# A change to a kernel

A Trainium2 kernel in Tile for eight cores. Each change is traced through the code before it is run; then its result is given, and at the end why.

## The inputs

From the reference program:

~~~python
D_MODEL = 1024
BATCH = 1
SEQ = 512
DEPTH = 2
GRID_W = 64
CTX_LEN = 256
N_DIFF_HEADS = 6
DIFF_HEAD_DIM = 64
DIFF_V_DIM = 2 * DIFF_HEAD_DIM
N_FOURIER_GROUPS = 4
FOURIER_GROUP_DIM = 64
ATTN_QK_W = N_DIFF_HEADS * 2 * DIFF_HEAD_DIM
ATTN_V_W = N_DIFF_HEADS * DIFF_V_DIM
FOURIER_W = N_FOURIER_GROUPS * FOURIER_GROUP_DIM
EVEN_IN_W = 2 * ATTN_QK_W + ATTN_V_W + FOURIER_W
EVEN_MIX_W = ATTN_V_W + FOURIER_W
CONV_K = 3
N_EXPERTS = 16
EC_CAPACITY_FACTOR = 2
D_EXPERT = 1024
ROPE_BASE = 10000.0
Q_BLOCK = 128
EPS = 1e-6
N_EVEN = (DEPTH + 1) // 2
N_ODD = DEPTH // 2
kernel_name = 'hybrid_diffattn_fourier_shortconv_ecmoe_dit'
_drawn_inputs = setup_float32
def setup_float32(seed: int = 0) -> dict:
    key = jax.random.key(0)
    ks = jax.random.split(key, 24)
    def nrm(k, shape, s):
        return jax.random.normal(k, shape, jnp.float32) * s
    D = D_MODEL
    return {
        'x': nrm(ks[0], (BATCH, SEQ, D), 1.0),
        'c': nrm(ks[1], (BATCH, D), 1.0),
        'ctx': nrm(ks[2], (BATCH, CTX_LEN, D), 1.0),
        'c_ctx': nrm(ks[3], (D,), 1.0),
        'ada_w': nrm(ks[4], (DEPTH, D, 6 * D), 0.5 * D ** -0.5),
        'ada_b': nrm(ks[5], (DEPTH, 6 * D), 0.02),
        'norm_mix': 1.0 + nrm(ks[6], (DEPTH, D), 0.02),
        'norm_ffn': 1.0 + nrm(ks[7], (DEPTH, D), 0.02),
        'attn_w_in': nrm(ks[8], (N_EVEN, D, EVEN_IN_W), D ** -0.5),
        'attn_q_norm': 1.0 + nrm(ks[9], (N_EVEN, DIFF_HEAD_DIM), 0.02),
        'attn_k_norm': 1.0 + nrm(ks[10], (N_EVEN, DIFF_HEAD_DIM), 0.02),
        'lam_q1': nrm(ks[11], (N_EVEN, DIFF_HEAD_DIM), 0.1),
        'lam_k1': nrm(ks[12], (N_EVEN, DIFF_HEAD_DIM), 0.1),
        'lam_q2': nrm(ks[13], (N_EVEN, DIFF_HEAD_DIM), 0.1),
        'lam_k2': nrm(ks[14], (N_EVEN, DIFF_HEAD_DIM), 0.1),
        'attn_subln': 1.0 + nrm(ks[15], (N_EVEN, DIFF_V_DIM), 0.02),
        'attn_w_out': nrm(ks[16], (N_EVEN, EVEN_MIX_W, D), EVEN_MIX_W ** -0.5),
        'conv_w_in': nrm(ks[17], (N_ODD, D, 3 * D), D ** -0.5),
        'conv_w': nrm(ks[18], (N_ODD, CONV_K, D), CONV_K ** -0.5),
        'conv_w_out': nrm(ks[19], (N_ODD, D, D), D ** -0.5),
        'router_w': nrm(ks[20], (DEPTH, D, N_EXPERTS), D ** -0.5),
        'moe_w_gate': nrm(ks[21], (DEPTH, N_EXPERTS, D, D_EXPERT), D ** -0.5),
        'moe_w_up': nrm(ks[22], (DEPTH, N_EXPERTS, D, D_EXPERT), D ** -0.5),
        'moe_w_down': nrm(ks[23], (DEPTH, N_EXPERTS, D_EXPERT, D), D_EXPERT ** -0.5),
    }
def setup_float32(seed=0):
    import zlib
    import numpy as np
    out = dict(_drawn_inputs(seed))
    spreads = {}
    factors = {'norm_mix': 4.19,
     'norm_ffn': 6.275,
     'attn_q_norm': 8.0,
     'attn_k_norm': 8.0,
     'lam_k1': 6.627,
     'lam_q2': 7.221,
     'lam_k2': 8.0,
     'attn_subln': 8.0}
    for name, (base, spread) in spreads.items():
        noise = np.random.default_rng([zlib.crc32(name.encode()), seed]).standard_normal(out[name].shape)
        drawn = base * np.exp(spread * noise) if base else spread * noise
        out[name] = __import__('jax').numpy.asarray(drawn.astype(out[name].dtype))
    for name, factor in factors.items():
        out[name] = (out[name] * factor).astype(out[name].dtype)
    return out
def setup_inputs():
    return {k: jnp.asarray(v).astype(jnp.bfloat16) for k, v in setup_float32(0).items()}
~~~

## The kernel

This version passes the check below. Parts that the changes do not touch are left out, as marked.

~~~python
import numpy as np
from concourse import mybir
import concourse.bass as bass
F = mybir.dt
ACT = mybir.ActivationFunctionType
ALU = mybir.AluOpType
AX = mybir.AxisListType
GROUPS = [list(range(8))]
EPS = 1e-6
def input_shard_spec():
    a = ("core_a", "core_b", "hbm")
    return {
# ... lines 13 to 19 left out
def _tables():
    p = np.arange(128)
    block = (p[:, None] // 64 == p[None, :] // 64).astype(np.float32)
    inv = 10000.0 ** (-np.arange(16, dtype=np.float32) / 16)
    d = p % 64
    f = inv[d % 16]
    isrow = (d < 32).astype(np.float32)
    sign = np.where((p % 32) < 16, -1.0, 1.0).astype(np.float32)
    r8 = np.arange(8, dtype=np.float32)
    c64 = np.arange(64, dtype=np.float32)
    cr = np.cos(f[:, None] * r8) * isrow[:, None]
    cc = np.cos(f[:, None] * c64) * (1 - isrow)[:, None]
    sr = np.sin(f[:, None] * r8) * (isrow * sign)[:, None]
    sc = np.sin(f[:, None] * c64) * ((1 - isrow) * sign)[:, None]
    sel2 = np.stack([(p < 64), (p >= 64)], 1).astype(np.float32)
    iota = np.broadcast_to(np.arange(64, dtype=np.float32), (128, 64))
    masks = np.stack([p == 3, p == 1], 1).astype(np.float32)
    c32 = np.concatenate([block, cr, cc, sr, sc, sel2, iota, masks], 1).astype(np.float32)
    t = np.arange(512)
    ang = 2 * np.pi * ((t[:, None] * t[None, :]) % 512) / 512
    dft = np.concatenate([np.cos(ang), np.sin(ang)], 1).astype(np.float16)
    dft = dft.reshape(4, 128, 1024).transpose(1, 0, 2)
    k = np.arange(64)
    a64 = 2 * np.pi * ((k[:, None] * k[None, :]) % 64) / 64
    t64 = np.zeros((8, 64, 64), np.float16)
    for r in range(8):
        j = (r % 2) * 32 + np.arange(32)
        t64[r, :, :32] = np.cos(a64[:, j])
        t64[r, :, 32:] = -np.sin(a64[:, j])
    tok = 4 * p[:, None] + np.arange(4)[None, :]
    oth = (4 * np.arange(128)[None, :] + np.arange(4)[:, None]).reshape(-1)
    import ml_dtypes
    tb = np.where(oth[None, None, :] < tok[:, :, None], -1e-37, 1e-37).astype(ml_dtypes.bfloat16)
    return c32, np.ascontiguousarray(dft), t64, tb
def kernel(tc, ins, outs):
# ... lines 55 to 58 left out
    dft_d = nc.inline_tensor(dft_np, name="cstdft")
    tb_d = nc.inline_tensor(tb_np, name="csttb")
    t64_d = nc.inline_tensor(t64_np, name="cstt64")
    NC32 = c32_np.shape[1]
    V, S, P, T, Q = nc.vector, nc.scalar, nc.gpsimd, nc.tensor, nc.sync
    pid = nc.partition_id()
    es = contextlib.ExitStack()
    with es:
# ... lines 67 to 74 stand in the diff
            if prev is not None:
                tc.add_manual_dep(inst.ins, prev, mybir.DependencyInfo(mybir.DependencyClass.NoSync, mybir.DependencyReason.DATA))
            last[q] = inst.ins.name
            return inst
        def ld(out, in_):
            return chained("q", Q.dma_start(out=out, in_=in_))
        def sml(shape, dt, name):
            return ps.tile(shape, dt, name=name, tag="sml", bufs=2)
        def busy(n, get=big):
            w = get([128, 512], F.float32, "busy")
            for _ in range(n):
                chained("pe", T.matmul(w[:], lhsT=ones_h[:], rhs=ones_h[:, 0:1].to_broadcast([128, 512]), start=True, stop=True, skip_group_check=True))
# ... lines 87 to 91 left out
        def col(ap, shape):
            return ap.unsqueeze(2).to_broadcast(shape)
# ... lines 94 to 96 left out
        ident_b = cp.tile([128, 128], F.bfloat16, name="ident_b")
# ... lines 98 to 108 left out
        at = tc.sbuf_pool(name="attn", bufs=1)
        A = at.__enter__()
        xs = A.tile([128, 6, 1024], F.bfloat16, name="xs", tag="T1")
# ... lines 112 to 114 left out
        wf = A.tile([128, 8, 64], F.bfloat16, name="wf")
        t64 = A.tile([64, 64], F.float16, name="t64")
        xo = cp.tile([64, 1024], F.bfloat16, name="xo", tag="x2a")
# ... lines 118 to 121 left out
        sel2 = c32[:, o0 + 144:o0 + 146]
# ... lines 123 to 125 left out
        epsc = cp.tile([128, 1], F.float32, name="epsc")
        V.memset(epsc[:], EPS)
        idf = A.tile([128, 128], F.float32, name="idf", tag="nhi")
# ... lines 129 to 131 left out
        V.tensor_scalar(ident_b[:], idf[:], 0.0, None, op0=ALU.is_equal)
# ... lines 133 to 136 left out
        ones_h = cp.tile([128, 128], F.float16, name="ones_h")
        V.memset(ones_h[:], 1.0)
        onesr = cp.tile([1, 128], F.float32, name="onesr")
        V.memset(onesr[:], 1.0)
        epsw = cp.tile([4, 128], F.bfloat16, name="epsw")
        V.memset(epsw[:], 64 * EPS / 3)
        prm_ps = sml([128, 64], F.bfloat16, "prm_ps")
        T.transpose(prm_ps[:, 0:32], rows[:], ident_b[0:32, 0:32])
        prm = cp.tile([128, 64], F.float32, name="prm")
        cvec, nmix, nffn = prm[:, 0:16], prm[:, 16:32], prm[:, 32:48]
        gq, gk, subl = prm[:, 48:49], prm[:, 49:50], prm[:, 50:51]
# ... lines 148 to 150 left out
        S.activation(sl[:], cvec, ACT.Exp, scale=-1.0)
# ... lines 152 to 162 left out
        def ada_k(ad, l, wt, nv, mm, ks):
            for k in ks:
                for j in range(6):
                    mm(ad[:, j], lhsT=wt[:, k, j * 128:(j + 1) * 128], rhs=cv[:, 0:2 * nv, k], start=(k == 0 and j == 0), stop=False, skip_group_check=True)
            if ks[-1] == 7:
                for j in range(6):
                    mm(ad[:, j], lhsT=adab[0:1, l, j * 128:(j + 1) * 128], rhs=bsel[:, 0:2 * nv], start=False, stop=True, skip_group_check=True)
        def ada_sum(ad, l, nv):
            adl = cp.tile([128, 6, nv], F.float32, name=f"adl{l}")
            return adl, V.tensor_reduce(adl[:], ad.rearrange("p j (v h) -> p j v h", h=2), op=ALU.add, axis=AX.X)
# ... lines 173 to 176 left out
        adps = sml([128, 6, 4], F.float32, "ad")
        ada_k(adps[:], 0, adaw, 2, T.matmul, range(8))
        adl0, _ = ada_sum(adps[:], 0, 2)
# ... lines 180 to 193 left out
        ld(wf[:], wsrc[:, :, bass.ds((pid // 2) * 64 + 2304, 64)])
# ... lines 195 to 197 left out
        for n, nm in enumerate(["lam_q1", "lam_q2", "lam_k1", "lam_k2"]):
            ld(lamv[:, n], ins[nm][:])
        ld(xo[:], ins["x"][0, bass.ds(pid * 64, 64), :])
        dft = cp.tile([128, 4, 1024], F.float16, name="dft", tag="adaw")
        ld(dft[:], dft_d[:])
# ... lines 203 to 228 left out
        def pe(*a_, **k_):
            return chained("pe", T.matmul(*a_, **k_))
        def act(*a_, **k_):
            return chained("act", S.activation(*a_, **k_))
        def affine(src, l, c_sh, v, nm, which, mul=1.0):
            a = cp.tile([128, 8], F.float32, name=nm)
            V.tensor_scalar(a[:], chunk(src, c_sh + 1, v), 1.0, mul, op0=ALU.add, op1=ALU.mult)
            V.tensor_mul(a[:], a[:], which[:, l * 8:(l + 1) * 8])
            return a
        ssq = A.tile([128, 6], F.float32, name="ssq")
        rsx = A.tile([128, 6], F.float32, name="rsx")
        nrx = A.tile([128, 6], F.float32, name="nrx")
        junk = s3[:, 1536:2560]
        xT = cp.tile([128, 8, 768], F.bfloat16, name="xT", tag="T2")
        nrow4 = A.tile([4, 768], F.bfloat16, name="nrow4")
        n2row = A.tile([4, 768], F.bfloat16, name="n2row")
        sh4 = A.tile([128, 2, 8, 4], F.bfloat16, name="sh4")
        whi = A.tile([128, 8, 384], F.bfloat16, name="whi", tag="T4")
        wlo = A.tile([128, 8, 384], F.bfloat16, name="wlo", tag="T5")
        wvx = A.tile([128, 8, 192], F.float16, name="wvx")
        wvc = A.tile([128, 8, 128], F.float16, name="wvc")
        t1_ = s2[:, 0:2560].rearrange("p (a b) -> p a b", a=2)
        qk, sq = t1_[:, 0], t1_[:, 1]
        srow4 = A.tile([4, 832], F.bfloat16, name="srow4")
        shi = A.tile([4, 832], F.bfloat16, name="shi")
        rkf = s3[:, 0:1536].rearrange("p (a b) -> p a b", a=2)
# ... lines 255 to 264 stand in the diff
        v16 = A.tile([128, 6, 128], F.float16, name="v16")
        z16 = A.tile([128, 4, 64], F.float16, name="z16")
        kp = big([128, 1024], F.float32, "kp")
        swp = big([128, 1024], F.float32, "swp")
        qs = big([128, 1024], F.float32, "qs")
        qp, ssk = qs[:, 0:512], qs[:, 512:1024]
        def xt(i):
            tp = sml([128, 8, 128], F.bfloat16, "tp")
            for k in range(8):
                chained("pe", T.transpose(tp[:, k], xs[:, i, k * 128:(k + 1) * 128], ident_b[:]))
            chained("dve", V.tensor_copy(xT[:, :, i * 128:(i + 1) * 128], tp[:]))
        def square(i):
            act(junk, xs[:, i], ACT.Square, accum_out=ssq[:, i:i + 1])
        def norms(a, b):
            act(ssq[:, a:b], ssq[:, a:b], ACT.Ln, scale=1.0 / 1024, bias=epsc[:])
            act(nrx[:, a:b], ssq[:, a:b], ACT.Exp, scale=0.5)
        nr4 = A.tile([128, 6, 4], F.bfloat16, name="nr4")
        def norm_rows(a, b):
            chained("dve", V.tensor_scalar(nr4[:, a:b], col(nrx[:, a:b], [128, b - a, 4]), -1.0, None, op0=ALU.mult))
            chained("dve", V.scalar_tensor_tensor(nr4[:, a:b, 3], nrx[:, a:b], -1.0, nr4[:, a:b, 0], op0=ALU.mult, op1=ALU.subtract))
            nps = sml([4, (b - a) * 128], F.float32, "nps")
            for i in range(a, b):
                pe(nps[:, (i - a) * 128:(i - a + 1) * 128], lhsT=nr4[:, i], rhs=ident_b[:], start=True, stop=True)
            return nps
        def norm_out(nps, a, b):
            n = slice(a * 128, b * 128)
            chained("dve", V.tensor_copy(nrow4[:, n], nps[:]))
        def norm_sq(nps, a, b):
            act(n2row[:, a * 128:b * 128], nps[:], ACT.Square)
        def wmul(eng, q, tmp, src, a):
            for h in range(2):
                k = slice(4 * h, 4 * h + 4)
                chained(q, eng.tensor_tensor(tmp[:, k], src[:, k], col(a[:, k], [128, 4, 128]), op=ALU.mult))
        def whi_(tmp, c, h):
            k = slice(4 * h, 4 * h + 4)
            chained("act", S.copy(whi[:, k, c:c + 128], tmp[:, k]))
        def wlo_(eng, q, tmp, c):
            for h in range(2):
                k = slice(4 * h, 4 * h + 4)
                chained(q, eng.tensor_tensor(wlo[:, k, c:c + 128], tmp[:, k], whi[:, k, c:c + 128], op=ALU.subtract))
        def proj(dst, w, n0, n, wc, first):
            for k in range(8):
                pe(dst, lhsT=w[:, k, wc:wc + 128], rhs=xT[:, k, n0:n0 + n], start=(first and k == 0), stop=False)
        def shift(dst, n0, n, s0):
            pe(dst, lhsT=srow4[:, s0:s0 + 128], rhs=nrow4[:, n0:n0 + n], start=False, stop=True)
        def srows(v, o, w0, w1):
            for k in range(8):
                pe(swp[0:4, o:o + w1 - w0], lhsT=sh4[:, v, k], rhs=win[:, k, w0:w1], start=(k == 0), stop=(k == 7))
# ... lines 313 to 321 stand in the diff
        def dve(i_):
            return chained("dve", i_)
        def pool(i_):
            return chained("pool", i_)
        busy(6, sml)
        for i in range(2):
            xt(i)
            square(i)
        busy(2, sml)
# ... lines 331 to 338 left out
        for v in range(2):
            dve(V.tensor_copy(sh4[:, v], col(chunk(ad0, 0, v), [128, 8, 4])))
            dve(V.tensor_sub(sh4[:, v, :, 2], chunk(ad0, 0, v), sh4[:, v, :, 0]))
# ... lines 342 to 345 left out
        proj(kp[:, 0:512], whi, 0, 512, 0, True)
# ... lines 347 to 351 left out
        srows_out(128, 256, swp[0:4, 128:256])
        norm_sq(nps0, 0, 4)
        proj(kp[:, 0:512], wlo, 0, 512, 0, False)
        shift(kp[:, 0:512], 0, 512, 128)
        pool(P.tensor_tensor(cosT, col(cr, [128, 8, 64]), cc_.unsqueeze(1).to_broadcast([128, 8, 64]), op=ALU.add))
        pool(P.tensor_tensor(sinT, col(sr, [128, 8, 64]), sc_.unsqueeze(1).to_broadcast([128, 8, 64]), op=ALU.add))
        prm_p2 = sml([128, 32], F.bfloat16, "prm_p2")
        chained("pe", T.transpose(prm_p2[:], rows2[:], ident_b[0:32, 0:32]))
        dve(V.tensor_copy(prm[:, 32:54], prm_p2[:, 0:22]))
        lm = cp.tile([1, 2, 64], F.float32, name="lm")
        ls = cp.tile([1, 2], F.float32, name="ls")
        subl8 = cp.tile([128, 1], F.float32, name="subl8")
        neglam = cp.tile([128, 1], F.float32, name="neglam")
        dve(V.tensor_scalar(subl8[:], subl, 0.8, None, op0=ALU.mult))
        dve(V.tensor_mul(lm[:], lamv[:, 0:2], lamv[:, 2:4]))
        dve(V.tensor_reduce(ls[:], lm[:], op=ALU.add, axis=AX.X))
        whi_(wtmp[1], 256, 0)
        whi_(wtmp[1], 256, 1)
        xt(4)
        xt(5)
        whi_(wtmp[0], 128, 0)
        act(sq[:, 0:512], kp[:, 0:512], ACT.Square)
        whi_(wtmp[0], 128, 1)
        wlo_(V, "dve", wtmp[0], 128)
# ... lines 376 to 382 stand in the diff
        def rope(a, dst, tmp):
            pool(P.tensor_mul(dst, qk[:, a:a + 512], cosf))
            dve(V.stream_shuffle(tmp, qk[:, a:a + 512], shuf))
            dve(V.tensor_mul(tmp, tmp, sinf))
            return lambda: dve(V.tensor_add(dst, dst, tmp))
        add_k = rope(0, kf[:, 0:512], rt[:, 0])
        wlo_(V, "dve", wtmp[1], 256)
        dve(V.tensor_sub(ls[:, 0:1], ls[:, 1:2], ls[:, 0:1]))
        dve(V.tensor_scalar_add(ls[:, 0:1], ls[:, 0:1], -0.2))
        srows_out(0, 128, swp[0:4, 0:128])
        srows_out(512, 640, swp[0:4, 512:640])
        square(5)
        norms(4, 6)
        proj(qp, wlo, 0, 512, 128, False)
        shift(qp, 0, 512, 0)
        nps1 = norm_rows(4, 6)
        pool(P.tensor_tensor(wvx[:, :, 0:128], win[:, :, 256:384], col(ax[:], [128, 8, 128]), op=ALU.mult))
        pool(P.tensor_tensor(wvx[:, :, 128:192], wf[:], col(ax[:], [128, 8, 64]), op=ALU.mult))
        pool(P.tensor_tensor(wvc[:], win[:, :, 256:384], col(ac[:], [128, 8, 128]), op=ALU.mult))
# ... lines 402 to 418 stand in the diff
        def v_proj(h, js=(0, 1)):
            w, s0, n = (wvx, 256, 192) if h < 2 else (wvc, 640, 128)
            if js[0] == 0:
                vps[h] = sml([128, 2, 192], F.float32, "vp")
            vp = vps[h]
            for j in js:
                i = 2 * h + j
# ... lines 426 to 458 stand in the diff
                chained("act", S.mul(v16[:, i], vps[h][:, j, 0:128], rsx[:, i:i + 1]))
                if h < 2:
                    chained("act", S.mul(f16[:, i], vps[h][:, j, 128:192], rsx[:, i:i + 1]))
        def z_mid():
            ftp = sml([64, 512], F.float16, "ftp")
            for i in range(4):
                chained("pe", T.transpose(ftp[:, i * 128:(i + 1) * 128], f16[:, i], ident_h[:]))
            dve(V.tensor_copy(fT[:], ftp[:]))
        def z_out():
            zp = sml([128, 4, 64], F.float32, "zp")
# ... lines 469 to 476 stand in the diff
        for n in range(2):
            ld(adaw1[:, 4 * n:4 * n + 4], asrc1[:, 4 * n:4 * n + 4])
        load_moe(0, 1, WN[1], range(4), wp)
        wc = cp.tile([128, 8, 384], F.bfloat16, name="wc", tag="T3")
        csrc = ins["conv_w_in"][0].rearrange("(k p) f -> p k f", p=128)
        for n in range(3):
            ld(wc[:, :, n * 128:(n + 1) * 128], csrc[:, :, bass.ds(pid * 128 + n * 1024, 128)])
        tb = cp.tile([128, 4, 512], F.bfloat16, name="tb")
        ld(tb[:], tb_d[:])
        oT = cp.tile([128, 512], F.float16, name="oT")
# ... lines 487 to 513 stand in the diff
            chained("dve", V.reciprocal(sm[:], sm[:]))
            for m in range(2):
                d0 = (2 * i + m) % 4 * 128
                dgs[i, m] = t2_[:, 6, d0:d0 + 128]
                if m == 0:
                    chained("dve", V.tensor_scalar(dgs[i, m], ident_h[:], sm[:, 0:1], None, op0=ALU.mult))
                else:
# ... lines 521 to 586 stand in the diff
                ada1(range(4))
# ... lines 588 to 595 stand in the diff
                act_exp(i + 1, 1)
            if i > 0:
                dve_o(i - 1)
            if i < 2:
# ... lines 600 to 620 stand in the diff
        exchange([
            (oTr[:], oT[:], dict(rearrange="R p (S t) -> S p R t"), oTr[:]),
            (yFr[:], yF[:], dict(rearrange="R (p u) (S t) -> S (R p) u t", sizes=dict(u=2)), yFr[:]),
        ], [oTr, yFr])
        late["ad1"] = ada_ex(1, adl1, 1)
        wr32 = cp.tile([128, 2, 8, 16], F.float32, name="wr32")
        def affine_c(src, l, c_sh, nm, which):
            a_ = cp.tile([128, 8], F.float32, name=nm)
# ... lines 629 to 631 left out
        def router_prep(l, ad, nm):
            af = affine_c(ad, l, 3, "af" + nm, nffn)
            aw = cp.tile([128, 8, 16], F.float32, name="aw" + nm, tag="aw")
            dve(V.tensor_mul(aw[:], wr32[:, l], col(af[:], [128, 8, 16])))
            awp = cp.tile([128, 8, 32], F.float16, name="awp" + nm)
            dve(V.tensor_copy(awp[:, :, 0:16], aw[:]))
            dve(V.tensor_sub(awp[:, :, 16:32], aw[:], awp[:, :, 0:16]))
            sp = sml([64, 16], F.float32, "shr")
            for m in range(8):
                pe(sp[:], lhsT=chunk(ad, 3)[:, m:m + 1].to_broadcast([128, 64]), rhs=wr32[:, l, m], start=(m == 0), stop=(m == 7))
            sb = cp.tile([64, 16], F.float32, name="shrb" + nm)
# ... lines 643 to 653 stand in the diff
            am1 = affine_c(late["ad1"], 1, 0, "am1", nmix)
            wcs = cp.tile([128, 8, 384], F.float16, name="wcs", tag="T2")
            for n in range(3):
                q = slice(n * 128, n * 128 + 128)
                pool(P.tensor_tensor(wcs[:, :, q], wc[:, :, q], col(am1[:], [128, 8, 128]), op=ALU.mult))
            dcw = cp.tile([128, 3, 128], F.bfloat16, name="dcw")
            for n in range(3):
                pool(P.tensor_scalar(dcw[:, n], ident_b[:], cw[:, n:n + 1], None, op0=ALU.mult))
            ad1 = late["ad1"]
# ... lines 663 to 669 left out
            late.update(wcs=wcs, gm64=gm64, s64=s64, dcw=dcw, sh2=sh2)
        def prep1_bias():
            late["rp1"] = router_prep(1, late["ad1"], "b")
            bp = sml([128, 3, 2], F.float32, "bp")
            for n in range(3):
                for k in range(8):
                    pe(bp[:, n], lhsT=wc[:, k, n * 128:(n + 1) * 128], rhs=late["sh2"][:, k], start=(k == 0), stop=(k == 7))
            cb = cp.tile([128, 3], F.float32, name="cb")
            dve(V.tensor_reduce(cb[:], bp[:], op=ALU.add, axis=AX.X))
# ... lines 679 to 686 stand in the diff
            x1 = cp.tile(B3, F.float32, name="x1" + nm)
            for h in range(2):
                yp = sml([128, 4, 64], F.float32, "yp" + nm)
                for mm in range(4):
                    m = 4 * h + mm
                    for n, k in enumerate(order):
                        chained("pe", T.matmul(yp[:, mm], lhsT=w[:, k, m * 128:(m + 1) * 128], rhs=rhs_k(k), start=(n == 0), stop=(n == 7)))
                for mm in range(4):
                    m = 4 * h + mm
                    chained("dve", V.scalar_tensor_tensor(x1[:, m], yp[:, mm], gcol[:, m:m + 1], xin[:, m], op0=ALU.mult, op1=ALU.add))
            return x1
        def moe(l, x1, rp, sh, gcol, nm, hooks):
# ... lines 699 to 702 left out
            lgm = big([64, 64], F.float32, "lgm")
            lg, ms = lgm[:, 0:32], lgm[:, 32:33]
            htp = [sml([64, 512], F.float16, "htp") for n in range(2)]
            for h in range(2):
                q = slice(4 * h, 4 * h + 4)
                chained("act", S.copy(xh[:, q], x1[:, q]))
                chained("act", S.activation(sqs[:, q], x1[:, q], ACT.Square))
                chained("dve", V.tensor_sub(xl[:, q], x1[:, q], xh[:, q]))
            for h in range(2):
                for m in range(4 * h, 4 * h + 4):
                    chained("pe", T.matmul(lg, lhsT=xh[:, m], rhs=aw[:, m], start=(m == 0), stop=False, skip_group_check=True))
                for m in range(4 * h, 4 * h + 4):
                    chained("pe", T.transpose(htp[h][:, (m % 4) * 128:(m % 4 + 1) * 128], xh[:, m], ident_h[:]))
                for m in range(4 * h, 4 * h + 4):
                    chained("pe", T.matmul(ms, lhsT=sqs[:, m], rhs=mean_b[:, 0:1], start=False, stop=(m == 7), skip_group_check=True))
                for m in range(4 * h, 4 * h + 4):
                    chained("pe", T.matmul(lg[:, 0:16], lhsT=xl[:, m], rhs=aw[:, m, 0:16], start=False, stop=(m == 7), skip_group_check=True))
            r64 = B.tile([64, 1], F.float32, name="r64", tag="r64", bufs=1)
            chained("act", S.activation(r64[:], ms, ACT.Ln, bias=epsc[0:64]))
            chained("act", S.activation(r64[:], r64[:], ACT.Exp, scale=-0.5))
            lgs = B.tile([64, 16], F.float32, name="lgs", tag="lgs", bufs=1)
            chained("dve", V.scalar_tensor_tensor(lgs[:], lg[:, 0:16], r64[:], shrb[:], op0=ALU.mult, op1=ALU.add))
            chained("dve", V.scalar_tensor_tensor(lgs[:], lg[:, 16:32], r64[:], lgs[:], op0=ALU.mult, op1=ALU.add))
            mx = B.tile([64, 1], F.float32, name="mx", tag="mx", bufs=1)
            chained("dve", V.tensor_reduce(mx[:], lgs[:], op=ALU.max, axis=AX.X, negate=True))
# ... lines 728 to 730 left out
            chained("act", S.activation(aff[:], lgs[:], ACT.Exp, bias=mx[:], accum_out=asum[:]))
            chained("act", S.mul(hm[:, 512:1024], htp[1][:], r64[:]))
# ... lines 733 to 735 left out
            chained("dve", V.tensor_scalar(aff[:], aff[:], asum[:], None, op0=ALU.mult))
# ... lines 737 to 742 left out
            busy(8)
            ars = []
            for j in range(2):
                ar = sml([128, 4, 128], F.float32, "ar")
                ars.append(ar)
                for i in range(4):
                    chained("pe", T.transpose(ar[:, i], acol[:, i, j:j + 1].to_broadcast([128, 128]), ident))
            busy(6)
# ... lines 751 to 754 left out
            xgs = [big([128, 4, 128], F.float32, "xg") for n in range(2)]
            nacol = B.tile([128, 4], F.float32, name="nacol", tag="nacol", bufs=1)
            chained("dve", V.tensor_scalar(nacol[:], acol[:, :, 1], -1.0, None, op0=ALU.mult))
# ... lines 758 to 760 left out
            def pool_rank(i, j):
                n = i - 2
                chained("act", S.activation(diff[:, n], ars[j][:].rearrange("p a q -> p (a q)"), ACT.Identity, bias=nacol[:, i:i + 1]))
# ... lines 764 to 767 left out
            def choose(i):
# ... lines 769 to 771 left out
                for m in range(8):
                    chained("pe", T.matmul(xgs[m // 4][:, m % 4], lhsT=hall[:, i, m * 128:(m + 1) * 128], rhs=sel[:, i].rearrange("p j s -> p (j s)"),
# ... lines 774 to 789 left out
            chained("dve", V.tensor_scalar(rank2[:, 2:4, 1], rank2[:, 2:4, 1], 0.5, 256.0, op0=ALU.mult, op1=ALU.add))
# ... lines 791 to 796 left out
            for m in range(4):
                chained("dve", V.tensor_scalar(xg16[:, m], xgs[0][:, m], af[:, m:m + 1], sh[:, m:m + 1], op0=ALU.mult, op1=ALU.add))
                chained("act", S.activation(xg16[:, m + 4], xgs[1][:, m], ACT.Identity, scale=af[:, m + 4:m + 5], bias=sh[:, m + 4:m + 5]))
            hooks["gather"](xg16)
            act = B.tile([128, 2, 8, 64], F.float16, name="act", tag="act", bufs=1)
            for j in range(2):
                gu = big([128, 2, 2, 4, 64], F.float32, "gu")
                w2 = [wts[l, WN[0], j], wts[l, WN[1], j]]
                if j == 0:
                    for kn, k in enumerate((0, 4, 1, 5, 2, 6, 3, 7)):
                        for f in range(8):
                            for n in range(2):
                                chained("pe", T.matmul(gu[:, f // 4, n, f % 4], lhsT=w2[n][:, k, f * 128:(f + 1) * 128], rhs=xg16[:, k, 0:64],
                                                       start=(kn == 0 and f % 4 == 0 and n == 0), stop=(kn == 7), skip_group_check=True))
                else:
                    for f in range(8):
                        for n in range(2):
                            for k in range(8):
                                chained("pe", T.matmul(gu[:, f // 4, n, f % 4], lhsT=w2[n][:, k, f * 128:(f + 1) * 128], rhs=xg16[:, k, 64:128], start=(k == 0), stop=(k == 7)))
                th = B.tile([128, 8, 64], F.float32, name="th", tag="th", bufs=1)
                for h in range(2):
                    q = slice(4 * h, 4 * h + 4)
                    chained("act", S.activation(th[:, q], gu[:, h, 0], ACT.Silu))
                    chained("dve", V.tensor_mul(act[:, j, q], th[:, q], gu[:, h, 1]))
                if j == 0:
                    stp = sml([128, 4, 128], F.float16, "stp")
                    for i in range(4):
                        chained("pe", T.transpose(stp[:, i], selg[:, i].rearrange("p j s -> p (j s)"), ident_h[:]))
                    sgT = B.tile([128, 128, 4], F.float16, name="sgT", tag="sgT", bufs=1)
                    chained("act", S.copy(sgT[:].rearrange("p q i -> p i q"), stp[:]))
# ... lines 827 to 830 left out
            yps = [sml([128, 512], F.float32, "ype") for n in range(2)]
            for h in range(2):
                for n in range(2):
                    for f in range(4 * h, 4 * h + 4):
                        for j in range(2):
                            chained("pe", T.matmul(yps[n][j * 64:(j + 1) * 64, :], lhsT=act[:, j, f], rhs=wts[l, WN[2], j][:, f, n * 512:(n + 1) * 512],
                                                   start=(f == 0), stop=(f == 7), skip_group_check=True))
            chained("dve", V.tensor_copy(y16[:, 0:512], yps[0][:]))
            chained("act", S.copy(y16[:, 512:1024], yps[1][:]))
            part = B.tile([128, 2, 8, 4, 64], F.float16, name="part", tag="X1", bufs=1)
            rec = [B.tile([128, 8, 4, 64], F.float16, name="rec", tag=f"rec{n}", bufs=1) for n in range(2)]
            for pr in range(4):
                cps = big([128, 2, 512], F.float32, "cps")
                for mm in range(2):
                    m = 2 * pr + mm
                    chained("pe", T.matmul(cps[:, mm], lhsT=y16[:, m * 128:(m + 1) * 128], rhs=sgT[:].rearrange("p q i -> p (q i)"), start=True, stop=True))
                o = part[:, pr // 2, :, 2 * (pr % 2):2 * (pr % 2) + 2].rearrange("p s m t -> p m s t")
                i_ = cps[:].rearrange("p m (s t) -> p m s t", s=8)
                if pr % 2 == 0:
                    chained("dve", V.tensor_copy(o, i_))
                else:
                    chained("act", S.copy(o, i_))
            hooks["wait"]()
            exchange([(rec[n][:], part[:, n], dict(rearrange="R p S m t -> S p R m t"), rec[n][:]) for n in range(2)], rec)
            for n in range(2):
                mq = sml([128, 4, 64], F.float32, "mp")
                for r in range(8):
                    chained("pe", T.matmul(mq[:], lhsT=ident_h[:], rhs=rec[n][:, r], start=(r == 0), stop=(r == 7)))
                for mm in range(4):
                    m = n * 4 + mm
                    chained("dve", V.scalar_tensor_tensor(x2[:, m], mq[:, mm], gcol[:, m:m + 1], x1[:, m], op0=ALU.mult, op1=ALU.add))
# ... lines 862 to 864 left out
        x1 = out_proj(wo, lambda k: oTr[:, k] if k < 6 else yFr[:, k - 6], chunk(ad0, 2), late["xoT"], "a", range(8))
        def half0(n, x2):
            if n == 0:
                late["h1"] = B.tile(B3, F.float16, name="h1")
                late["nsq"] = B.tile(B3, F.bfloat16, name="nsq", tag="nsq", bufs=1)
            q = slice(4 * n, 4 * n + 4)
            chained("act", S.copy(late["h1"][:, q], x2[:, q]))
            act(late["nsq"][:, q], x2[:, q], ACT.Square)
            if n == 1:
                late["nss"] = sml([128, 64], F.float32, "nss")
# ... lines 875 to 889 left out
        x2 = moe(0, x1, late["rp0"], chunk(ad0, 3), chunk(ad0, 5), "a", dict(ex=after_ex0, gather=after_gather0, ffn0=after_ffn0, recv=after_recv0, half=half0, wait=prep1_bias))
# ... lines 891 to 905 left out
        for nn, n, ks in ((0, 1, (0, 1, 2, 3)), (1, 2, (0, 1, 2, 3)), (0, 1, (4, 5, 6, 7)), (1, 2, (4, 5, 6, 7)), (2, 0, range(8))):
# ... lines 907 to 943 left out
        def out_half(n, x4):
            tp = sml([64, 512], F.bfloat16, "otp")
# ... lines 946 to 948 left out
        moe(1, x3, late["rp1"], chunk(ad1, 3), chunk(ad1, 5), "b", dict(ex=after_ex1, gather=after_gather1, ffn0=nop, recv=nop, half=out_half, wait=lambda: busy(5)))
# ... lines 950 to 954 left out
~~~

## The check

Each version is built for the chip and then run in the instruction-level simulator with its race detector on. The run must end, and the outputs must be finite and agree with the reference within bounds. A version can fail by a data race, a semaphore race, a deadlock, NaN or inf, wrong values, a read of memory that it has not written, or a refusal by the build. The simulator fills memory that was never written with NaN and refuses most reads of bytes that still belong to an earlier tile. Tile gives a tile its slot at its first write; tiles of one tag take their slots in the order in which the code first writes them, while other ready work may be reordered; a deadlock over slots is found when the kernel is built.

## Change 1, to the kernel above

~~~diff
--- before.py
+++ after.py
@@ -67,8 +67,10 @@
         cp = es.enter_context(tc.sbuf_pool(name="cp", bufs=1))
         wp = es.enter_context(tc.sbuf_pool(name="wp", bufs=1))
         ps = es.enter_context(tc.psum_pool(name="ps", bufs=1))
+        bank = {"p": tc.psum_pool(name="pb0", bufs=1)}
+        bigs = bank["p"].__enter__()
         def big(shape, dt, name):
-            return ps.tile(shape, dt, name=name, tag="big", bufs=3)
+            return bigs.tile(shape, dt, name=name, tag="big", bufs=3)
         last = {}
         def chained(q, inst):
             prev = last.get(q)
@@ -255,10 +257,8 @@
         rk, kf = rkf[:, 0], rkf[:, 1]
         rt = s1[:, 2048:3584].rearrange("p (a b) -> p a b", a=3)
         khl = A.tile([128, 2, 768], F.float16, name="khl", tag="khl")
-        qhl = A.tile([128, 2, 512], F.bfloat16, name="qhl")
+        qhl = A.tile([128, 2, 512], F.float16, name="qhl")
         wtmp = [s1[:, 1024 * n:1024 * n + 1024].rearrange("p (a b) -> p a b", a=8) for n in range(2)]
-        rq = A.tile([128, 4, 2], F.float32, name="rq")
-        nrq = A.tile([128, 4, 2], F.float32, name="nrq")
         shuf = [(i + 16) % 32 for i in range(32)]
         cosf, sinf = s2[:, 2560:3072], s2[:, 3072:3584]
         cosT, sinT = (t_.rearrange("p (a b) -> p a b", a=8) for t_ in (cosf, sinf))
@@ -313,9 +313,9 @@
         def srows_out(a, b, src):
             chained("act", S.copy(shi[:, a:b], src))
             chained("dve", V.scalar_tensor_tensor(srow4[:, a:b], shi[:, a:b], msks, src, op0=ALU.mult, op1=ALU.subtract))
-        def sums(dst, a, n):
+        def sums(dst, a, n, t0):
             pe(dst, lhsT=block, rhs=sq[:, a:a + n], start=True, stop=False)
-            pe(dst, lhsT=epsw[:], rhs=n2row[:, a:a + n], start=False, stop=True)
+            pe(dst, lhsT=epsw[:], rhs=n2row[:, t0:t0 + n], start=False, stop=True)
         def rinv(dst, src, scale):
             act(dst, src, ACT.Ln, scale=scale)
             act(dst, dst, ACT.Exp, scale=-0.5)
@@ -376,7 +376,7 @@
         chained("act", S.mul(qk[:, 0:512], kp[:, 0:512], gk))
         act(ls[:], ls[:], ACT.Exp)
         proj(qp, whi, 0, 512, 128, True)
-        sums(ssk, 0, 512)
+        sums(ssk, 0, 512, 0)
         rinv(rk[:, 0:512], ssk, 1.0 / 64)
         srows(0, 0, 0, 128)
         srows(1, 512, 128, 256)
@@ -402,17 +402,40 @@
         add_k()
         dve(V.tensor_mul(kf[:, 0:512], kf[:, 0:512], rk[:, 0:512]))
         chained("act", S.copy(khl[:, 0, 0:512], kf[:, 0:512]))
+        act(sq[:, 768:1280], qp, ACT.Square)
         chained("act", S.mul(qk[:, 768:1280], qp, gq))
         norm_out(nps1, 4, 6)
         norm_sq(nps1, 4, 6)
+        dve(V.tensor_sub(khl[:, 1, 0:512], kf[:, 0:512], khl[:, 0, 0:512]))
         qf = rt[:, 2]
         add_q = rope(768, qf, rt[:, 1])
-        act(sq[:, 768:1280], qp, ACT.Square)
         proj(kp[:, 512:768], whi, 512, 256, 256, True)
         proj(kp[:, 512:768], wlo, 512, 256, 256, False)
         shift(kp[:, 512:768], 512, 256, 512)
+        sums(kp[:, 0:512], 768, 512, 0)
         srows(0, 256, 256, 384)
+        for k in range(8):
+            pe(swp[0:4, 768:832], lhsT=sh4[:, 0, k], rhs=wf[:, k], start=(k == 0), stop=(k == 7))
+        act(sq[:, 512:768], kp[:, 512:768], ACT.Square)
+        chained("act", S.mul(qk[:, 512:768], kp[:, 512:768], gk))
+        sums(ssk[:, 0:256], 512, 256, 512)
         srows(1, 640, 256, 384)
+        pe(swp[:, 1023:1024], lhsT=onesr[:], rhs=ls[:, 0:1], start=True, stop=True)
+        rkq = rt[:, 0]
+        rinv(rkq, kp[:, 0:512], 1.0)
+        act(rsx[:], ssq[:], ACT.Exp, scale=-0.5)
+        add_q()
+        srows_out(256, 384, swp[0:4, 256:384])
+        srows_out(384, 448, swp[0:4, 768:832])
+        dve(V.tensor_mul(qf, qf, rkq))
+        rinv(rk[:, 512:768], ssk[:, 0:256], 1.0 / 64)
+        chained("act", S.copy(qhl[:, 0], qf))
+        dve(V.tensor_mul(kf[:, 512:768], qk[:, 512:768], rk[:, 512:768]))
+        chained("act", S.copy(khl[:, 0, 512:768], kf[:, 512:768]))
+        dve(V.tensor_sub(qhl[:, 1], qf, qhl[:, 0]))
+        dve(V.tensor_sub(khl[:, 1, 512:768], kf[:, 512:768], khl[:, 0, 512:768]))
+        srows_out(640, 768, swp[0:4, 640:768])
+        dve(V.tensor_copy(neglam[:], swp[:, 1023:1024]))
         vps = {}
         f16 = A.tile([128, 4, 64], F.float16, name="f16")
         fT = A.tile([64, 512], F.float16, name="fT")
@@ -426,33 +449,6 @@
                 for k in range(8):
                     pe(vp[:, j, 0:n], lhsT=xT[:, k, i * 128:(i + 1) * 128], rhs=w[:, k, 0:n], start=(k == 0), stop=False)
                 pe(vp[:, j, 0:n], lhsT=nrow4[:, i * 128:(i + 1) * 128], rhs=srow4[:, s0:s0 + n], start=False, stop=True)
-        pe(swp[:, 1023:1024], lhsT=onesr[:], rhs=ls[:, 0:1], start=True, stop=True)
-        for k in range(8):
-            pe(swp[0:4, 768:832], lhsT=sh4[:, 0, k], rhs=wf[:, k], start=(k == 0), stop=(k == 7))
-        act(sq[:, 512:768], kp[:, 512:768], ACT.Square)
-        chained("act", S.mul(qk[:, 512:768], kp[:, 512:768], gk))
-        act(rsx[:], ssq[:], ACT.Exp, scale=-0.5)
-        srows_out(256, 384, swp[0:4, 256:384])
-        srows_out(384, 448, swp[0:4, 768:832])
-        skc = ssk
-        ssq_ps = skc[:, 256:264].rearrange("p (a b) -> p a b", a=4)
-        sums(skc[:, 0:256], 512, 256)
-        v_proj(0, (0,))
-        for i in range(4):
-            pe(ssq_ps[:, i], lhsT=sq[:, 768 + i * 128:768 + (i + 1) * 128], rhs=sel2, start=True, stop=False)
-            pe(ssq_ps[:, i], lhsT=n2row[:, i * 128:(i + 1) * 128], rhs=epsw[:, 0:2], start=False, stop=True)
-        add_q()
-        chained("act", S.copy(qhl[:, 0], qf))
-        rinv(rk[:, 512:768], skc[:, 0:256], 1.0 / 64)
-        dve(V.tensor_sub(khl[:, 1, 0:512], kf[:, 0:512], khl[:, 0, 0:512]))
-        dve(V.tensor_sub(qhl[:, 1], qf, qhl[:, 0]))
-        dve(V.tensor_mul(kf[:, 512:768], qk[:, 512:768], rk[:, 512:768]))
-        chained("act", S.copy(khl[:, 0, 512:768], kf[:, 512:768]))
-        dve(V.tensor_sub(khl[:, 1, 512:768], kf[:, 512:768], khl[:, 0, 512:768]))
-        rinv(rq[:], ssq_ps, 1.0)
-        dve(V.tensor_scalar(nrq[:], rq[:], -1.0, None, op0=ALU.mult))
-        srows_out(640, 768, swp[0:4, 640:768])
-        dve(V.tensor_copy(neglam[:], swp[:, 1023:1024]))
         def v_evac(h):
             for j in range(2):
                 i = 2 * h + j
@@ -469,8 +465,11 @@
             for i in range(4):
                 pe(zp[:, i], lhsT=fT[:, i * 128:(i + 1) * 128], rhs=t64[:], start=True, stop=True)
             dve(V.tensor_copy(z16[:], zp[:]))
-        v_proj(0, (1,))
+        v_proj(0)
         v_evac(0)
+        bank["p"].__exit__(None, None, None)
+        bank["p"] = tc.psum_pool(name="pb1", bufs=1)
+        pairp = bank["p"].__enter__()
         load_moe(0, 1, WN[0], range(4), wp)
         adaw1 = cp.tile([128, 8, 768], F.bfloat16, name="adaw1", tag="T2")
         asrc1 = ins["ada_w"][1].rearrange("(k p) f -> p k f", p=128)
@@ -487,27 +486,31 @@
         yF = cp.tile([32, 512], F.float16, name="yF")
         t2_ = A.tile([128, 8, 768], F.float16, name="t2_", tag="T1")
         eall = t2_[:, 0:4]
-        sps, sms, dgs, apss, oos, orrs = {}, {}, {}, {}, {}, {}
+        pairs, sms, dgs, apss, oos, orrs = {}, {}, {}, {}, {}, {}
         a2v = [eall[:, j] for j in range(4)]
+        span = [slice(0, 768), slice(768, 1536)]
+        place = {(0, 0): (0, 0, 512), (0, 1): (512, 512, 256), (1, 0): (1024, 0, 512), (1, 1): (768, 512, 256)}
+        order = [(0, 0, 0), (1, 1, 0), (1, 1, 1), (0, 0, 1), (1, 1, 2), (1, 0, 0), (0, 0, 2), (1, 0, 1), (0, 1, 0), (0, 1, 1), (1, 0, 2), (0, 1, 2)]
+        prods = ((0, 0), (1, 0), (0, 1))
         def aTv(i):
             return t2_[:, 4 + i % 2].rearrange("p (k q) -> p k q", k=6)
-        def pe_scores(*tiles):
-            for im in tiles:
-                sps[im] = big([128, 1024], F.float32, "sp")
-            for o, n in ((0, 512), (512, 256)):
-                for x, (qi, ki) in enumerate(((0, 0), (1, 0), (0, 1))):
-                    for i, m in tiles:
-                        r = slice(m * 64, (m + 1) * 64)
-                        chained("pe", T.matmul(sps[i, m][:, o:o + n], lhsT=qhl[r, qi, i * 128:(i + 1) * 128], rhs=khl[r, ki, o:o + n], start=(x == 0), stop=(x == 2)))
+        def new_pair():
+            return pairp.tile([128, 1536], F.float32, name="pair", tag="pair", bufs=2)
+        def pe_scores(i):
+            pr = pairs[i] = new_pair()
+            for m, part, x in order:
+                o, k0, n = place[m, part]
+                qi, ki = prods[x]
+                r = slice(m * 64, (m + 1) * 64)
+                chained("pe", T.matmul(pr[:, o:o + n], lhsT=qhl[r, qi, i * 128:(i + 1) * 128], rhs=khl[r, ki, k0:k0 + n], start=(x == 0), stop=(x == 2)))
         def dve_max(i, m):
             if m == 0:
                 sms[i, "nb"] = A.tile([128, 2], F.float32, name="nb", tag="nb", bufs=2)
                 sms[i, "sm"] = A.tile([128, 2], F.float32, name="sm", tag="sm", bufs=2)
             nb = sms[i, "nb"]
-            chained("dve", V.reduce_max(nb[:, m:m + 1], sps[i, m][:, 0:768], axis=AX.X))
-            chained("dve", V.tensor_scalar(nb[:, m:m + 1], nb[:, m:m + 1], nrq[:, i, m:m + 1], None, op0=ALU.mult))
+            chained("dve", V.tensor_reduce(nb[:, m:m + 1], pairs[i][:, span[m]], op=ALU.max, axis=AX.X, negate=True))
         def act_exp(i, m):
-            chained("act", S.activation(a2v[(2 * i + m) % 4], sps[i, m][:, 0:768], ACT.Exp, scale=rq[:, i, m:m + 1],
+            chained("act", S.activation(a2v[(2 * i + m) % 4], pairs[i][:, span[m]], ACT.Exp,
                                         bias=sms[i, "nb"][:, m:m + 1], accum_out=sms[i, "sm"][:, m:m + 1]))
         def dve_dg(i):
             sm = sms[i, "sm"]
@@ -521,66 +524,74 @@
                     chained("dve", V.tensor_scalar(dgs[i, m], ident_h[:], sm[:, 1:2], neglam[:], op0=ALU.mult, op1=ALU.mult))
         def pe_probs(i):
             for h in range(2):
-                aps = apss[i, h] = sml([128, 3, 128], F.float32, "aps")
+                aps = apss[i, h] = sml([128, 4, 128], F.float32, "aps")
                 for kt in range(3):
                     for m in range(2):
-                        kt_ = h * 3 + kt
-                        kk = kt_ * 128
+                        kk = (h * 3 + kt) * 128
+                        if m == 1:
+                            kk = (kk + 256) % 768
                         chained("pe", T.matmul(aps[:, kt], lhsT=a2v[(2 * i + m) % 4][:, kk:kk + 128], rhs=dgs[i, m], start=(m == 0), stop=(m == 1)))
         def act_cp(i):
-            chained("act", S.copy(aTv(i)[:, 0:3], apss[i, 0][:]))
+            chained("act", S.copy(aTv(i)[:, 0:3], apss[i, 0][:, 0:3]))
         def dve_cp(i):
-            chained("dve", V.tensor_copy(aTv(i)[:, 3:6], apss[i, 1][:]))
+            chained("dve", V.tensor_copy(aTv(i)[:, 3:6], apss[i, 1][:, 0:3]))
         def pe_pv(i):
-            home = sps[i + 2, 1] if i < 2 else homes[i]
-            oos[i] = home[:, 768:1024].rearrange("p (a q) -> p a q", a=2)
+            oos[i] = apss[i, 0][:, 3]
             for kt in range(6):
-                chained("pe", T.matmul(oos[i][:, 0], lhsT=v16[:, kt], rhs=aTv(i)[:, kt], start=(kt == 0), stop=(kt == 5)))
+                chained("pe", T.matmul(oos[i], lhsT=v16[:, kt], rhs=aTv(i)[:, kt], start=(kt == 0), stop=(kt == 5)))
         def act_sq(i):
             osq = orrs[i, "q"] = A.tile([128, 128], F.float16, name="osq", tag="osq", bufs=2)
-            chained("act", S.activation(osq[:], oos[i][:, 0], ACT.Square, scale=0.125))
+            chained("act", S.activation(osq[:], oos[i], ACT.Square, scale=0.125))
+        def dve_pvc(i):
+            pvc = orrs[i, "v"] = A.tile([128, 128], F.float32, name="pvc", tag="pvc", bufs=2)
+            chained("dve", V.tensor_scalar(pvc[:], oos[i], subl8[:], None, op0=ALU.mult))
         def pe_ss(i):
-            chained("pe", T.matmul(oos[i][:, 1], lhsT=ones_h[:], rhs=orrs[i, "q"][:], start=True, stop=True))
+            chained("pe", T.matmul(apss[i, 1][:, 3], lhsT=ones_h[:], rhs=orrs[i, "q"][:], start=True, stop=True))
         def act_rs(i):
             orr = orrs[i] = A.tile([128, 128], F.float32, name="orr", tag="orr", bufs=2)
-            chained("act", S.activation(orr[:], oos[i][:, 1], ACT.Ln, scale=64.0 / 128, bias=epsc[:]))
+            chained("act", S.activation(orr[:], apss[i, 1][:, 3], ACT.Ln, scale=64.0 / 128, bias=epsc[:]))
             chained("act", S.activation(orr[:], orr[:], ACT.Exp, scale=-0.5))
         def dve_o(i):
-            chained("dve", V.scalar_tensor_tensor(oT[:, i * 128:(i + 1) * 128], oos[i][:, 0], subl8[:], orrs[i][:], op0=ALU.mult, op1=ALU.mult))
+            chained("dve", V.tensor_mul(oT[:, i * 128:(i + 1) * 128], orrs[i, "v"][:], orrs[i][:]))
         homes = {}
-        def new_home(i):
-            homes[i] = big([128, 1024], F.float32, "oo")
         def fourier(js):
+            if js[0] == 0:
+                homes[0] = new_pair()
             for j in js:
                 i, h = j // 2, j % 2
-                chained("pe", T.matmul(homes[2][0:32, 0:512], lhsT=z16[:, i, h * 32:(h + 1) * 32], rhs=dft[:, i, h * 512:(h + 1) * 512], start=(j == 0), stop=(j == 7)))
+                chained("pe", T.matmul(homes[0][0:32, 0:512], lhsT=z16[:, i, h * 32:(h + 1) * 32], rhs=dft[:, i, h * 512:(h + 1) * 512], start=(j == 0), stop=(j == 7)))
         def fourier_out():
-            chained("act", S.mul(yF[:], homes[2][0:32, 0:512], float(1.0 / np.sqrt(512.0 * 64.0))))
+            chained("act", S.mul(yF[:], homes[0][0:32, 0:512], float(1.0 / np.sqrt(512.0 * 64.0))))
         late = {}
+        def ad1_ps():
+            return homes[0][:, 512:524].rearrange("p (j v) -> p j v", j=6)
         def ada1(ks):
-            ada_k(homes[3][:, 0:12].rearrange("p (j v) -> p j v", j=6), 1, adaw1, 1, pe, ks)
-        pe_scores((0, 0), (0, 1))
-        pe_scores((1, 0))
+            ada_k(ad1_ps(), 1, adaw1, 1, pe, ks)
+        def own_tp():
+            tp = sml([128, 8, 64], F.bfloat16, "tpo")
+            for k in range(8):
+                chained("pe", T.transpose(tp[:, k], xo[:, k * 128:(k + 1) * 128], ident_b[0:64, 0:64]))
+            return tp
+        pe_scores(0)
         dve_max(0, 0)
         act_exp(0, 0)
         dve_max(0, 1)
+        pe_scores(1)
         v_proj(1)
-        pe_scores((1, 1))
-        v_proj(2)
         act_exp(0, 1)
         v_evac(1)
         dve_max(1, 0)
+        v_proj(2)
         z_mid()
         v_evac(2)
+        z_out()
         for i in range(4):
             dve_dg(i)
+            if i > 0:
+                act_rs(i - 1)
             if i < 3:
                 act_exp(i + 1, 0)
-            if i > 0:
-                act_rs(i - 1)
             pe_probs(i)
-            if i == 3:
-                new_home(3)
             if i == 2:
                 fourier(range(3, 8))
             if i == 3:
@@ -588,8 +599,7 @@
             if i < 3:
                 dve_max(i + 1, 1)
             if i < 2:
-                pe_scores((i + 2, 0))
-                pe_scores((i + 2, 1))
+                pe_scores(i + 2)
             act_cp(i)
             dve_cp(i)
             if i < 3:
@@ -600,21 +610,24 @@
                 dve_max(i + 2, 0)
             pe_pv(i)
             act_sq(i)
-            if i == 0:
-                z_out()
-            if i == 1:
-                new_home(2)
-                fourier(range(3))
+            dve_pvc(i)
             if i == 2:
                 fourier_out()
-            if i == 3:
-                ada1(range(4, 8))
             pe_ss(i)
+            if i == 1:
+                fourier(range(3))
+        ada1(range(4, 8))
         act_rs(3)
         dve_o(3)
-        adl1, adsum = ada_sum(homes[3][:, 0:12].rearrange("p (j v) -> p j v", j=6), 1, 1)
+        late["xoT"] = xoT = cp.tile([128, 8, 64], F.float32, name="xoT")
+        tpo = own_tp()
+        chained("act", S.copy(xoT[:], tpo[:]))
+        adl1, adsum = ada_sum(ad1_ps(), 1, 1)
         dve(adsum)
         at.__exit__(None, None, None)
+        bank["p"].__exit__(None, None, None)
+        bank["p"] = tc.psum_pool(name="pb2", bufs=1)
+        bigs = es.enter_context(bank["p"])
         B = es.enter_context(tc.sbuf_pool(name="late", bufs=1))
         oTr = cp.tile([128, 8, 64], F.float16, name="oTr")
         yFr = cp.tile([128, 2, 64], F.float16, name="yFr")
@@ -643,11 +656,6 @@
             dve(V.tensor_copy(sb[:], sp[:]))
             return af, awp, sb
         def own_prep():
-            late["xoT"] = xoT = cp.tile([128, 8, 64], F.float32, name="xoT")
-            tp = sml([128, 8, 64], F.bfloat16, "tpo")
-            for k in range(8):
-                chained("pe", T.transpose(tp[:, k], xo[:, k * 128:(k + 1) * 128], ident_b[0:64, 0:64]))
-            chained("act", S.copy(xoT[:], tp[:]))
             dve(V.tensor_copy(wr32[:], wrt[:]))
             late["rp0"] = router_prep(0, ad0, "a")
         def prep1_scale():
@@ -679,8 +687,8 @@
             cb64 = cp.tile([128, 1], F.float32, name="cb64")
             dve(V.tensor_scalar_mul(cb64[:], cb[:, 1:2], 1.0 / 64))
             late.update(cb=cb, cb64=cb64)
-        busy(6)
         own_prep()
+        busy(4)
         B3 = [128, 8, 64]
         load_moe(0, 0, WN[2], range(4), wp, oTr[0:1, 0, 0:1], V)
         def out_proj(w, rhs_k, gcol, xin, nm, order):
~~~

### Trace

1. Hunks in order.
- `big` moves to a new PSUM pool `pb0`, with the same tag and 3 bufs. `ps` keeps `sml`.
- `qhl` goes from bf16 to fp16. `rq` and `nrq` go.
- `sums` gains `t0`, the column into `n2row`. The first caller passes 0.
- The q/k tail is reordered. q sums go to `kp[:, 0:512]`, `rkq = rt[:, 0]`, and q is scaled before the split.
- The old tail goes, `v_proj(0)` becomes whole, `pb0` closes and `pb1` opens.
- Score tiles become `pair` [128,1536] fp32, bufs=2, with `place`/`order`. The max is negated and the exp loses its scale.
- `aps` grows to [128,4,128]. PV and the square sum take its fourth block, and `pvc` is new.
- `homes[0]` is a pair shared by `fourier` and `ada1`.
- `own_tp` moves earlier, `pb1` closes, `pb2` rebinds `bigs`, and `busy(6)` becomes `busy(4)`.

2. PSUM space: `sml` is 2 x 2 KiB, with `aps` at 4*128*4 = 2048 B, exactly one bank. `pb0` and `pb2` are 3 x 4 KiB = 12 KiB. `pb1` is 2 x 1536*4 = 12 KiB. Each phase is 16 KiB, all eight banks, and two of these pools are never open together.

3. Does anything touch a `pb0` tile after its close? `kp`, `swp` and `qs` are last read by `rinv(rkq, kp[:, 0:512], 1.0)`, `rinv(rk[:, 512:768], ssk[:, 0:256], ...)`, `srows_out(640, 768, ...)` and the `neglam` copy, all written before the exit. Between the exit and `pb2`, no printed line calls `big`. Afterwards `bigs = es.enter_context(bank["p"])` rebinds the variable that `big` reads, so `busy(4)` and `lgm` take live tiles. `at` closes while `pb1` is still open, but it is an SBUF pool.

4. The q norm. `sums(kp[:, 0:512], 768, 512, 0)` reads `sq[:, 768:1280]`, written by the moved `act(sq[:, 768:1280], qp, ACT.Square)`, and `n2row` 0:512, written by `norm_sq(nps0, 0, 4)`. Context keys use `sums(ssk[:, 0:256], 512, 256, 512)`, so `n2row` 512:768, written by `norm_sq(nps1, 4, 6)` earlier. `block` sums 64 partitions and leaves the sum on each, where `sel2` gave two columns per token. With scale 1.0, `rkq` equals the former `rq`, laid out feature-major. Multiplying `qf` by it replaces both `scale=rq` and `nrq`.

5. Are those bytes free? `kp[:, 0:512]` held K, read by the Square and `S.mul(qk[:, 0:512], ...)` earlier. Those are reads before a write in one tile, so they are tracked. `kp[:, 512:768]` is in the other 2 KiB bank. `rt[:, 0]` was the temporary of `add_k`, called before. `add_q` uses `rt[:, 1]` and precedes `V.tensor_mul(qf, qf, rkq)`, and the fp16 split follows that multiply. Range: q has unit norm times about 8, well inside fp16.

6. `swp` groups: columns 256:384 are in bank 0, while 768:832, 640:768 and 1023 are in bank 1. Each group stops before the next starts there. The Trainium skill's PSUM page says a starting matmul clears bits, not data, so finished columns stay. `ls` and `onesr` are written before the 1023 matmul. `srow4[:, 256:448]` is written before `v_proj(0)` reads it, and `rsx` before `v_evac(0)`.

7. Score banks. m=0 takes 0:512 (bank 0) and 512:768 (bank 1). m=1 takes 768:1024 (bank 1) and 1024:1536 (bank 2). Two groups share bank 1, on different row tiles (partitions 0:64 and 64:128). Do they interleave? By position in `order`: (1,1) is at 1, 2, 4 with stop at 4, and (0,1) is at 8, 9, 11. The start at 8 clears bits of a finished group, so no partial sum is lost.

8. Can the row tiles overlap in time in bank 1? Position 4 is row tile 64. Positions 5 and 7, (1,0,0) and (1,0,1), use the same rows with 512 columns each. The TensorE page says matmuls start and complete in program order. Position 8 therefore starts after 7 starts, which follows the 512-column stream of 5 on the same rows; position 4's 128-cycle drain fits inside that. Banks 0 and 2 each see one row tile only. The next `pe_scores` uses the other slot, and slot reuse waits for readers.

9. ACT exp of span 0:768 and DVE max of 768:1536 both read bank 1. They would collide if unordered, but they are two engines in one bank of one tile, which Tile serializes. The order is program order: `act_exp(0, 0)` then `dve_max(0, 1)`.

10. Key order. For m=1 the probabilities hold keys 512:768 first. In `pe_probs`, kk=0 becomes 256, kk=384 becomes 640, kk=512 becomes 0 and kk=640 becomes 128. These match `place`, and no 128-block wraps. `tensor_reduce(..., negate=True)` yields -max, the exp bias.

11. `aps` blocks: probabilities finish in blocks 0..2 before `pe_pv` starts block 3 in the same bank, and each group starts and stops alone. `act_cp` and `dve_cp` now read `[:, 0:3]`, so the unwritten fourth block is not read. `pe_ss` writes block 3 of `apss[i, 1]`, read by `act_rs(i)`.

12. `sml` slots. Before the loop the order is vp0, vp1, vp2, ftp, zp. ftp needs vp1, freed by `v_evac(1)`; zp needs vp2, freed by `v_evac(2)`, or ftp, freed by the copy into `fT`. All are written ahead. In the loop, i=1: `act_rs(0)` precedes `pe_probs(1)`, and `dve_pvc(0)` and `act_sq(0)` freed the other slot. i=3 is the same with `act_rs(2)`. `tpo` needs `apss[3, 0]`, read by `act_sq(3)` and `dve_pvc(3)`. No cycle.

13. `pair` slots: pair 2 needs pair 0, whose exps are issued before the loop. Pair 3 (i=1) needs pair 1, last read by `act_exp(1, 1)` in i=0. `homes[0]` (end of i=1) needs pair 2, last read by `act_exp(2, 1)` in i=1, whose `dve_max(2, 1)` comes earlier. No wait points forward.

14. `homes[0]`: Fourier writes 0:512 (bank 0), `ada1` writes 512:524 (bank 1), so their starts do not clear each other. `ada1(range(4))` at i=3 and `range(4, 8)` after the loop form one group. `ada_sum` reads it before the exit.

15. Left names: no printed line still uses `sps`, `rq`, `nrq`, `new_home` or `homes[3]`. `out_proj` shadows `order` with its parameter. `late["xoT"]` is set before `out_proj` reads it; `xo` was loaded early. `pvc` adds 1 KiB to `A`, less 64 B; the SBUF total cannot be formed.

16. Weighing: no printed line leads to a failure. The riskiest new access is the shared middle bank of a pair, written by two row tiles; `order` closes it with positions 5 and 7 between the two groups. Pool opening and closing in mid-kernel is a smaller doubt. The forecast is a pass.

Verdict before the run: it passes the check (chance of passing: 80 in 100).

### Result

The version failed with a data race.

~~~text
concourse.bass_interp.WorkerRaceCondition: Worker process crashed during simulation: 1 (exit code 1), 2 (exit code 1), 3 (exit code 1), 4 (exit code 1), 5 (exit code 1), 6 (exit code 1), 7 (exit code 1), 8 (exit code 1)
Worker 1 raised bass_rust.PsumBankConflict: PSUM bank conflict (core 0): PE WRITE(pair_639) and the earlier PE WRITE(pair_639) both use PSUM bank 3, partitions 0-31, and nothing orders them: the earlier instruction is PE instruction #490 and engine PE is only synchronized with PE instructions through #444. PSUM collision: two Tensor Engine matmuls from different row tiles (stationary operands at SBUF partitions 64 and 0, tiling mode 64x128) write the same PSUM bank quadrant (partitions 0-127 and 0-127) without ordering. The PE array runs different row tiles of one tiling mode concurrently; on  [cut]
Prior Instruction I-644 :  PE Matmult out=[dt.float32@pair_639_set+768:[[1536, 128], [1, 256]]] in=[dt.float16@khl_289_set+99584:[[1536, 64], [1, 256]], dt.float16@qhl_290_set+65536:[[1024, 64], [1, 128]]] start_tensor_calc=False stop_tensor_calc=True tile_size=(64, 128) tile_position=(64, 0) ldweights=False  layer=timed_kernel
Current Instruction I-648 :  PE Matmult out=[dt.float32@pair_639_set+512:[[1536, 128], [1, 256]]] in=[dt.float16@khl_289_set+512:[[1536, 64], [1, 256]], dt.float16@qhl_290_set:[[1024, 64], [1, 128]]] start_tensor_calc=True stop_tensor_calc=False tile_size=(64, 128) tile_position=(0, 0) ldweights=False  layer=timed_kernel
Prior Instruction Traceback:
File "kernel.py", line 575, in kernel
pe_scores(0)
File "kernel.py", line 505, in pe_scores
chained("pe", T.matmul(pr[:, o:o + n], lhsT=qhl[r, qi, i * 128:(i + 1) * 128], rhs=khl[r, ki, k0:k0 + n], start=(x == 0), stop=(x == 2)))
~~~

## Trying a fix

The prior write, I-644, is group (1, 1) with x=2: partitions 64 up, columns 768:1024. The current one, I-648, is (0, 1) with x=0: partitions 0 up, columns 512:768. `place` puts both in the middle bank of `pair`. Between them stand (1,0,0), (0,0,2) and (1,0,1), all PE instructions, which give queue order but no wait across row tiles; PE is synchronized only through #444, and the prior is #490. The message is cut after "concurrently; on". `place` and `order` set this off; every `pe_scores(i)` repeats it. A repair needs a completed read between the groups. The max of m=1 can be that read once (1,0,2) precedes (0,1,0): it waits for the m=1 writes, and Tile makes the next PE write in its bank wait for it. This keeps the packed pair and needs no extra storage.

~~~diff
--- before.py
+++ after.py
@@ -491,5 +491,5 @@
         span = [slice(0, 768), slice(768, 1536)]
         place = {(0, 0): (0, 0, 512), (0, 1): (512, 512, 256), (1, 0): (1024, 0, 512), (1, 1): (768, 512, 256)}
-        order = [(0, 0, 0), (1, 1, 0), (1, 1, 1), (0, 0, 1), (1, 1, 2), (1, 0, 0), (0, 0, 2), (1, 0, 1), (0, 1, 0), (0, 1, 1), (1, 0, 2), (0, 1, 2)]
+        order = [(0, 0, 0), (1, 1, 0), (1, 1, 1), (0, 0, 1), (1, 1, 2), (1, 0, 0), (0, 0, 2), (1, 0, 1), (1, 0, 2), (0, 1, 0), (0, 1, 1), (0, 1, 2)]
         prods = ((0, 0), (1, 0), (0, 1))
         def aTv(i):
@@ -500,4 +500,6 @@
             pr = pairs[i] = new_pair()
             for m, part, x in order:
+                if (m, part, x) == (0, 1, 0):
+                    dve_max(i, 1)
                 o, k0, n = place[m, part]
                 qi, ki = prods[x]
@@ -505,5 +507,5 @@
                 chained("pe", T.matmul(pr[:, o:o + n], lhsT=qhl[r, qi, i * 128:(i + 1) * 128], rhs=khl[r, ki, k0:k0 + n], start=(x == 0), stop=(x == 2)))
         def dve_max(i, m):
-            if m == 0:
+            if m == 1:
                 sms[i, "nb"] = A.tile([128, 2], F.float32, name="nb", tag="nb", bufs=2)
                 sms[i, "sm"] = A.tile([128, 2], F.float32, name="sm", tag="sm", bufs=2)
@@ -576,5 +578,4 @@
         dve_max(0, 0)
         act_exp(0, 0)
-        dve_max(0, 1)
         pe_scores(1)
         v_proj(1)
@@ -597,6 +598,4 @@
             if i == 3:
                 ada1(range(4))
-            if i < 3:
-                dve_max(i + 1, 1)
             if i < 2:
                 pe_scores(i + 2)
~~~

Each middle bank now passes from row tile 64 to row tile 0 through a DVE read, and both waits are on data or a shared bank. `nb` is first written by the m=1 max; its old slot was last read by exps issued earlier, so no wait points forward. No space is added. The open risks are the tracker covering different columns of one bank, and a numeric or remote fault hidden until now. A pass is likelier. Chance of passing: 80 in 100.

The patched version passed the check.

The pass confirms that the bank sharing between row tiles was the fault and that no second one stood behind it in this check; the patched version was not run on a chip. The patch cures it in every `pe_scores(i)` and keeps the packed pair. It gives up an overlap: `(0, 1, 0)` now waits for the max of m=1. That the shared bank alone makes PE wait rests on Tile's bank tracking. A completed read was not the only possible repair, as the try has it: giving each row tile its own banks, as before the change, also removes the conflict, at the price of the packed pair.

## Why change 1 failed

The deciding rule is in the message and on the Trainium skill's PSUM page: different row tiles must not write one bank at the same time, and software must order them. `chained` adds only a scheduling edge without a wait. Before the change, each `(i, m)` had its own `big` tile of two whole banks.

Chip harm is unclear: the same page reports error 1004 or wrong sums, measured on overlap, but two 512-column matmuls on rows 64:128 stand between, so overlap looks unlikely. Not run.

The trace in hindsight. Step 8 went wrong, and step 16 rested on it. It found the exact bank and the two row tiles, then closed with "Position 8 therefore starts after 7 starts, which follows the 512-column stream of 5 on the same rows". That is a duration estimate standing in for an ordering. Completion in program order and a 128-cycle drain were taken as protection, though the PSUM page asks software to synchronize row tiles, and no printed line makes PE wait between positions 4 and 8.

The removed line `sps[im] = big([128, 1024], F.float32, "sp")` showed the safe form. Step 7's reasoning on cleared bits holds, but concerns accumulation, not collision. Step 9 had the means of a repair at hand: Tile serializes two engines in one bank of one tile. The patched version puts such a read by DVE between the two groups.

To carry over. When a change packs the outputs of matmuls from different row tiles of one tiling mode into one PSUM tile, check by columns that no bank and quadrant receives two row tiles. If one does, look for an actual wait between them, such as a read by another engine: queue order and estimated streaming time do not satisfy the checker, and the Trainium skill leaves the ordering to software.
